# A change to a kernel

A Trainium2 kernel in raw Bass. Each change is traced through the code before it is run; then its result is given, and at the end why.

## The inputs

From the reference program:

~~~python
D_MODEL = 1024
BATCH = 1
SEQ = 512
DEPTH = 2
DEC_BATCH = 1
DEC_SEQ = 256
PAST_LEN = 128
HEAD_DIM = 64
N_ATT_HEADS = 8
N_KV_HEADS = 2
ATT_WIDTH = N_ATT_HEADS * HEAD_DIM
KV_WIDTH = N_KV_HEADS * HEAD_DIM
WINDOW = 128
BLOCK = 128
ROT_DIM = HEAD_DIM // 4
ROPE_THETA = 500000.0
MLSTM_WIDTH = D_MODEL - ATT_WIDTH
N_MLSTM_HEADS = 4
MLSTM_HEAD_DIM = MLSTM_WIDTH // N_MLSTM_HEADS
CHUNK = 128
CONV_WIDTH = 3
MIX_WIDTH = ATT_WIDTH + MLSTM_WIDTH
OFF_AQ = 0
OFF_AK = OFF_AQ + ATT_WIDTH
OFF_AV = OFF_AK + KV_WIDTH
OFF_MQ = OFF_AV + KV_WIDTH
OFF_MK = OFF_MQ + MLSTM_WIDTH
OFF_MV = OFF_MK + MLSTM_WIDTH
OFF_MO = OFF_MV + MLSTM_WIDTH
OFF_G = OFF_MO + MLSTM_WIDTH
N_GATE_COLS = 4 * N_MLSTM_HEADS
IN_WIDTH = OFF_G + N_GATE_COLS
N_MEM = 256
N_X_HEADS = 4
X_HEAD_DIM = D_MODEL // N_X_HEADS
N_EXPERTS = 16
N_GROUPS = 4
EXPERTS_PER_GROUP = N_EXPERTS // N_GROUPS
TOP_K = 2
D_FF_EXPERT = 512
MOE_BLOCK = 128
ALPHA = (2.0 * DEPTH) ** 0.25
BETA = (8.0 * DEPTH) ** -0.25
~~~

The reference program's inputs, by name, type and shape:

~~~text
x_prompt: float32 [1, 512, 1024]
x_sample: float32 [1, 256, 1024]
mem_prompt: float32 [1, 256, 1024]
mem_sample: float32 [1, 256, 1024]
w_in: float32 [2, 1024, 2832]
gate_bias: float32 [2, 16]
conv_w: float32 [2, 3, 1024]
conv_b: float32 [2, 1024]
attn_sink: float32 [2, 8]
attn_norm_g: float32 [2, 512]
mlstm_norm_g: float32 [2, 512]
w_out: float32 [2, 1024, 1024]
ln1_g: float32 [2, 1024]
ln1_b: float32 [2, 1024]
wq_mem: float32 [2, 1024, 1024]
wkv_mem: float32 [2, 1024, 2048]
wo_mem: float32 [2, 1024, 1024]
ln2_g: float32 [2, 1024]
ln2_b: float32 [2, 1024]
router_w: float32 [1024, 16]
router_bias: float32 [16]
w_gate: float32 [2, 16, 1024, 512]
w_up: float32 [2, 16, 1024, 512]
w_down: float32 [2, 16, 512, 1024]
ln3_g: float32 [2, 1024]
ln3_b: float32 [2, 1024]
~~~

## The kernel

This version passes the check below. Parts that the changes do not touch are left out, as marked.

~~~python
from contextlib import ExitStack
import numpy as np
import concourse.bass as bass
from concourse import mybir
F32 = mybir.dt.float32
F32R = mybir.dt.float32r
I32 = mybir.dt.int32
U32 = mybir.dt.uint32
ALU = mybir.AluOpType
ACT = mybir.ActivationFunctionType
AX = mybir.AxisListType
P = 128
DEPTH = 2
D = 1024
KD = D // P
SEQS = (512, 256)
T = sum(SEQS)
NC = T // P
# ... lines 19 to 38 left out
NE = 16
# ... lines 40 to 42 left out
BLOCKS = (2 * T - NE) // P + NE
XBLOCKS = BLOCKS + 2
EXPERT_ROWS = T
EXPERT_BLOCKS = EXPERT_ROWS // P
ID_COLS = 16
ALPHA = (2.0 * DEPTH) ** 0.25
NEG = -1e30
SLOTS = 3
# ... lines 51 to 112 left out
ROUTER_ORDER = ([("wx", 4, 0), ("wx", 4, 1)] + [("x3", c, h) for c in range(4) for h in range(2)] + [("rl", 0), ("wx", 5, 0),
                ("x3", 4, 0), ("x3", 4, 1), ("rl", 1), ("rk", 0), ("wx", 5, 1), ("rk", 1), ("x3", 5, 0), ("x3", 5, 1),
# ... lines 115 to 121 left out
def tile_plan():
# ... lines 123 to 133 left out
    for k in ("gi", "gf", "gs", "kt0", "kt1"):
# ... lines 135 to 174 left out
    for j in range(KD):
        for s in range(2):
            add(("qx", j, s), every)
    add(("sx", 0), (0, 1, 2))
    add(("sx", 1), (0, 1, 2))
    for i in range(12):
# ... lines 181 to 183 left out
        if i % 4 == 3:
            for m in range(4):
                add(("ox", i // 4, m), (3, 4))
            if i // 4:
                for c in (2 * (i // 4) - 2, 2 * (i // 4) - 1):
                    for h in range(2):
                        add(("wx", c, h), (5, 6, 7))
    for key in ROUTER_ORDER:
        add(key, {"wx": (5, 6, 7), "x3": (0, 1, 2), "rl": (4,), "rk": (3,)}[key[0]])
# ... lines 193 to 198 left out
UNITS = [
# ... lines 200 to 202 left out
    ("wv1", ("vm", 3, 1)), ("wq0", ("qx", 3, 1)), ("wq1", ("qx", KD - 1, 1)),
    ("wx0", ("wx", NC - 1, 1)), ("wx1", ("wx", NC - 1, 1)),
]
UNIT = {name: n for n, (name, _) in enumerate(UNITS)}
AHEAD = SLOTS
assert DEPTH == 2 and [name for name, _ in UNITS[:AHEAD]] == ["kvg", "q", "mk"]
def build_program(nc, x_prompt, x_sample, mem_prompt, mem_sample, w_in, gate_bias, conv_w, conv_b, attn_sink,
                  attn_norm_g, mlstm_norm_g, w_out, ln1_g, ln1_b, wq_mem, wkv_mem, wo_mem, ln2_g, ln2_b,
                  router_w, router_bias, w_gate, w_up, w_down, ln3_g, ln3_b, consts, y_prompt, y_sample,
                  stop_after=None):
    x_rows = nc.dram_tensor("x_rows", [T, D], F32).ap()
    slot_tokens = nc.dram_tensor("slot_tokens", [NE * EXPERT_ROWS, ID_COLS], F32).ap()
    slots_y = nc.dram_tensor("slots_y", [BLOCKS * P, D], F32).ap()
    with ExitStack() as ctx:
# ... lines 217 to 222 left out
        def lsem(name):
            s = sem(name)
            layer_sems.append(s)
            return s
# ... lines 227 to 235 left out
        ring = sb("weight_slots", SLOTS * 4096)
        y_t, y_parts = sb_both("mixed", NC * D)
        y = y_t[:, :].rearrange("p (c d) -> p c d", c=NC)
        qx = y_t[:, :].rearrange("p (k t) -> p k t", k=KD)
# ... lines 240 to 254 left out
        block_tokens = sb("block_tokens", ID_COLS)
# ... lines 256 to 259 left out
        def unit_view(name, cols, k=KD):
            s = UNIT[name] % SLOTS
            return ring[:, s * 4096:s * 4096 + k * cols].rearrange("p (k n) -> p k n", k=k)
# ... lines 263 to 305 left out
        NS_ = NC * NE
# ... lines 307 to 310 left out
        r_nb, r_end, r_start, r_slot = rt(NE), rt(NE), rt(NE), rt(NS_)
        r_cmp, r_cmp2 = rt(XBLOCKS * NE), rt(XBLOCKS * NE)
        r_be, r_bei, r_first, r_row = rt(XBLOCKS), rt(XBLOCKS, I32), rt(XBLOCKS), rt(XBLOCKS, I32)
        r_nbi = rt(1, I32)
# ... lines 315 to 322 left out
        x_in = [sem(f"x_loaded{i}") for i in range(3)]
# ... lines 324 to 345 left out
        s_masked = lsem("scores_masked")
        m_ready = lsem("row_max_ready")
        p_ready = lsem("probs_ready")
        cv_exp = lsem("conv_exp_ready")
        cv_used = lsem("conv_exp_used")
        o_exp = lsem("o_exp_ready")
        att_rs = lsem("attention_rms_ready")
        y_att = lsem("attention_half_ready")
        d_exp = lsem("decay_ready")
        d_masked = lsem("decay_masked")
        sw_ready = lsem("weights_ready")
        h_rs = lsem("h_rms_ready")
        y_ml = lsem("mlstm_half_ready")
        ln_var = lsem("ln_variance_ready")
        ln_rstd = lsem("ln_rstd_ready")
        x_ready = lsem("x_ready")
        xm_ready = lsem("cross_max_ready")
        xe_ready = lsem("cross_exp_ready")
        xp_ready = lsem("cross_probs_ready")
        sig_ready = lsem("router_exp_ready")
        mask_ready = lsem("expert_mask_ready")
        ids_loaded = lsem("block_tokens_loaded")
        tokens_loaded = lsem("token_numbers_loaded")
        slots_ready = lsem("slots_ready")
        ids_ready = lsem("block_experts_ready")
        y_ids_ready = lsem("output_slots_ready")
# ... lines 372 to 378 stand in the diff
        d_loaded = lsem("down_weights_loaded")
        xT_filled = lsem("block_xT_filled")
        xT_ready = lsem("block_xT_ready")
        g_filled = lsem("block_gate_filled")
        g_ready = lsem("block_silu_ready")
        u_filled = lsem("block_up_filled")
        ul_filled = lsem("block_up_left_filled")
        hl_done = lsem("block_h_left_ready")
        h_done = lsem("block_h_ready")
        hTl_filled = lsem("block_hT_left_filled")
        hTl_ready = lsem("block_hT_left_ready")
        hT_filled = lsem("block_hT_filled")
        hT_ready = lsem("block_hT_ready")
        y_filled = lsem("block_y_filled")
        yl_ready = lsem("block_y_left_ready")
        yr_ready = lsem("block_y_right_ready")
        y_stored = lsem("block_y_stored")
        all_stored = lsem("all_blocks_stored")
        mem_hi = lsem("memory_high_part_ready")
        w_hi = lsem("weights_high_part_ready")
        w_lo = lsem("weights_low_part_ready")
        ln_gained = lsem("layer_output_times_gain")
        ln_scaled = lsem("layer_output_scaled")
        x_out = lsem("layer_output_ready")
        def tile_filled(eng, key):
            b, use = TILES[key]
            eng.wait_ge(filled[b], use + 1)
# ... lines 406 to 421 left out
        def load_ahead(sp, layer):
# ... lines 423 to 426 left out
            for n, off in ((1, 0), (2, OFF_MK)):
                v = unit_view(UNITS[n][0], 512)
# ... lines 429 to 470 left out
        with nc.Fori(0, DEPTH) as l:
            with nc.Block() as block:
                @block.sync
                def _(sp):
                    def load_unit(name, last, n):
                        s = n % SLOTS
                        tile_filled(sp, UNITS[n - SLOTS][1])
                        if name == "mem":
                            v = ring[:, s * 4096:(s + 1) * 4096].rearrange("p (m d) -> p m d", m=2 * MC)
                            sp.dma_start(v[:, 0:MC, :], mem_prompt[0].rearrange("(m p) d -> p m d", p=P)).then_inc(unit_loaded[s], 16)
                            sp.dma_start(v[:, MC:2 * MC, :], mem_sample[0].rearrange("(m p) d -> p m d", p=P)).then_inc(unit_loaded[s], 16)
                            return
                        w, off = {"mq": (w_in, OFF_MQ), "mv": (w_in, OFF_MV),
                                  "mo": (w_in, OFF_MO), "wo0": (w_out, 0), "wo1": (w_out, 512), "wk0": (wkv_mem, 0),
                                  "wk1": (wkv_mem, 512), "wv0": (wkv_mem, 1024), "wv1": (wkv_mem, 1536),
                                  "wq0": (wq_mem, 0), "wq1": (wq_mem, 512), "wx0": (wo_mem, 0), "wx1": (wo_mem, 512)}[name]
                        src = w[l].rearrange("(k p) n -> p k n", p=P)[:, :, off:off + 512]
                        v = unit_view(name, 512)
                        for h in range(2):
                            sp.dma_start(v[:, 4 * h:4 * h + 4, :], src[:, 4 * h:4 * h + 4, :]).then_inc(unit_loaded[s], 16)
                    for n, (name, last) in enumerate(UNITS[AHEAD:], AHEAD):
                        load_unit(name, last, n)
                        if n == AHEAD + 1:
                            sp.wait_ge(zeros_made, 1)
                            with sp.If(l < 1):
                                each = NE * EXPERT_ROWS * ID_COLS // (P * 512)
                                sp.dma_start(slot_tokens.rearrange("(p r) n -> p (r n)", p=P).rearrange("p (b n) -> p b n", b=each),
                                             zero_rows.unsqueeze(1).broadcast_to([P, each, 512])).then_inc(zeros_stored, 16)
                                for h in range(2):
                                    sp.dma_start(slots_y.rearrange("(b p) d -> p b d", p=P)[:, :, 512 * h:512 * h + 512],
# ... lines 501 to 533 stand in the diff
                        sp.wait_ge(u_filled, n_blocks + 1)
                        sp.wait_ge(y_filled, 2 * n_blocks + 1)
                        load_ahead(sp, nc.s_assert_within(l + 1, 1, DEPTH - 1, skip_runtime_bounds_check_because="only before the last layer"))
                    with sp.If(l > DEPTH - 2):
                        for c in range(NC):
                            out = (y_prompt, y_sample)[SEQ_OF[c]]
                            sp.wait_ge(x_out, c + 1)
                            sp.dma_start(out[0].rearrange("(c p) d -> c p d", p=P)[c - BASE[SEQ_OF[c]]], x[:, c, :]).then_inc(out_stored, 16)
                @block.gpsimd
                def _(pool):
                    nc.gpsimd.memset(va[:, :, :, MD:MD + 1], 1.0).then_inc(ones_made, 1)
                    m = 0
                    for g, (h, s) in enumerate(ML_GROUPS):
                        for sc in range(CHUNKS[s]):
                            for d in range(2):
                                pool.wait_ge(d_exp, m + 1)
                                diag = dec[:, m // 2 % 2, d, 0:P] if d == 0 else dec[:, m // 2 % 2, d, sc * P:(sc + 1) * P]
                                sign = 1 if d == 0 else -1
                                nc.gpsimd.affine_select(out=diag, in_=diag, compare_op=ALU.is_ge, fill=0.0, base=0,
                                                        pattern=[[sign, P]], channel_multiplier=-sign).then_inc(d_masked, 1)
                                m += 1
                    pool.wait_ge(zeros_stored, 48)
                    pool.wait_ge(tokens_loaded, 16)
                    for g, (c0, n) in enumerate(ROUTER_PARTS):
                        pool.wait_ge(slots_ready, g + 1)
                        for c in range(c0, c0 + n):
                            for a in range(2):
                                nc.gpsimd.indirect_dma_start(
# ... lines 562 to 580 stand in the diff
                    pool.wait_ge(all_stored, 1)
                    for c in range(NC):
                        for a in range(2):
                            nc.gpsimd.indirect_dma_start(
                                gath[:, a, c, :], None, slots_y[:, :],
                                bass.IndirectOffsetOnAxis(ap=y_ids[:, a * NC + c:a * NC + c + 1].bitcast(U32), axis=0)).then_inc(gathered[c], 16)
                    pool.wait_ge(ln_rows_loaded[2], 32)
                    for c in range(NC):
                        pool.wait_ge(ln_scaled, c + 1)
                        nc.gpsimd.tensor_tensor(x[:, c, :], x[:, c, :], lnb, ALU.add).then_inc(x_out, 1)
# ... lines 591 to 597 stand in the diff
                    steps = [0]
                    def step(ins):
                        steps[0] += 1
                        ins.then_inc(act_done, 1)
                        act.wait_ge(act_done, steps[0])
                    signals = {}
                    def own(sem_):
                        signals[sem_.name] = signals.get(sem_.name, 0) + 1
                        act.wait_ge(sem_, signals[sem_.name])
                    def rstd(out, var, n, scale, eps):
                        step(nc.scalar.activation(out, var, ACT.Ln, bias=eps, scale=scale))
                        return nc.scalar.activation(out, out, ACT.Exp, scale=-0.5)
                    def drain_copy(key, out, cols, parts=P):
                        tile_filled(act, key)
                        nc.scalar.activation(out, bank_of(key)[0:parts, 0:cols], ACT.Copy).then_inc(drain_sem(key), 1)
                        tile_drained(act, key)
                    act.preload_act_table_set("natural_log_exp_and_others")
                    for dst, src in ((gbias[:, :], gate_bias), (sink[:, :], attn_sink), (gmix[:, 0:ATT], attn_norm_g),
                                     (gmix[:, ATT:D], mlstm_norm_g)):
                        act.dma_start(dst, src[l].partition_broadcast(P)).then_inc(rows_loaded, 16)
                    act.dma_start(z[0:24, 0:P], conv_w[l].rearrange("t (j p) -> (t j) p", p=P)).then_inc(taps_loaded, 16)
                    act.dma_start(z[24:32, 0:P], conv_b[l].rearrange("(j p) -> j p", p=P)).then_inc(taps_loaded, 16)
                    for c in range(NC):
                        tile_filled(act, ("q", c))
                        nc.scalar.activation(y[:, c, 0:ATT].rearrange("p (j t d) -> p t j d", j=GRP, t=NKV),
                                             bank_of(("q", c))[:, :].rearrange("p (t j d) -> p t j d", j=GRP, t=NKV),
                                             ACT.Copy).then_inc(drain_sem(("q", c)), 1)
# ... lines 625 to 627 left out
                    tile_filled(act, ("gs",))
                    step(nc.scalar.activation(rows[:, 0, 512:T], bank_of(("gs",))[0:8, 0:256], ACT.Copy))
                    nc.scalar.activation(rows[:, 1, 512:T], bank_of(("gs",))[0:8, 256:512], ACT.Copy).then_inc(drain_sem(("gs",)), 1)
                    tile_drained(act, ("gs",))
                    tile_drained(act, ("gf",))
                    tile_drained(act, ("gs",))
# ... lines 634 to 637 left out
                    for c in range(NC):
                        key = ("qt", c)
                        tile_filled(act, key)
# ... lines 641 to 646 left out
                    def stream_tile(key):
# ... lines 648 to 656 left out
                        elif key[0] == "v":
                            tile_filled(act, key)
# ... lines 659 to 661 left out
                        else:
                            tile_filled(act, key)
# ... lines 664 to 671 left out
                    for i in range(13):
                        w = slot_tiles(i)
                        if i:
                            n = keys_of(GROUP_ORDER[i - 1][0])[1] * P
                            for j in range(GRP):
                                key = ("pt", i - 1, j)
                                tile_filled(act, key)
# ... lines 679 to 695 left out
                    def drain_turned(key, c, h):
                        tile_filled(act, key)
# ... lines 698 to 701 left out
                    for g in range(10):
                        if g < 8:
                            h, s = ML_GROUPS[g]
                            n = CHUNKS[s]
                            for d in range(2):
                                key = ("rb", g, d)
                                tile_filled(act, key)
# ... lines 709 to 754 left out
                    for k in range(KD):
                        key = ("mt", k)
                        tile_filled(act, key)
# ... lines 758 to 763 left out
                    def split_quarter(q):
# ... lines 765 to 767 left out
                        tile_filled(act, ("wo", NC - 1, 1) if q == 1 else QUARTERS[q - 2][1] if q > 1 else ("mt", KD - 1))
# ... lines 769 to 773 left out
                    for q in range(8):
                        for key in QUARTERS[q]:
                            if key[0] == "km":
                                drain_copy(key, km[:, key[1], :], 512)
                            else:
                                tile_filled(act, key)
# ... lines 780 to 789 left out
                    for j in range(KD):
                        for s in range(2):
                            lo = BASE[s] * P
                            drain_copy(("qx", j, s), qx[:, j, lo:lo + SEQS[s]], SEQS[s])
                    def cross_tail(cp):
                        for m in range(0, 4, 2):
                            key = ("ox", cp, m)
                            tile_filled(act, key)
# ... lines 798 to 804 left out
                    for i in range(12):
                        act.wait_ge(xm_ready, i + 1)
                        key = ("sx", i)
                        if i >= 2:
                            tile_filled(act, ("px", i - 2))
# ... lines 810 to 819 left out
                        if i:
                            c, hp = X_ITEMS[i - 1]
                            key = ("px", i - 1)
                            tile_filled(act, key)
                            if (i - 1) % 4 == 0 and i > 1:
                                tile_filled(act, ("ox", (i - 1) // 4 - 1, 3))
                            nc.scalar.activation(xpt[:, 2 * hp:2 * hp + 2, :, (c % 2) * P:(c % 2 + 1) * P],
                                                 bank_of(key)[:, :].rearrange("p (h m t) -> p h m t", h=2, m=MC),
                                                 ACT.Copy).then_inc(drain_sem(key), 1)
                            tile_drained(act, key)
                        if i and (i - 1) % 4 == 3:
                            cross_tail((i - 1) // 4)
                    c, hp = X_ITEMS[11]
                    key = ("px", 11)
                    tile_filled(act, key)
                    nc.scalar.activation(xpt[:, 2 * hp:2 * hp + 2, :, P:2 * P],
                                         bank_of(key)[:, :].rearrange("p (h m t) -> p h m t", h=2, m=MC),
                                         ACT.Copy).then_inc(drain_sem(key), 1)
                    tile_drained(act, key)
                    cross_tail(2)
                    for key in ROUTER_ORDER:
                        if key[0] == "wx" and key[2] == 1:
                            ln_scale(xl + key[1])
                        elif key[0] == "x3":
                            drain_turned(key, key[1], key[2])
                        elif key[0] == "rl":
                            c0, n = ROUTER_PARTS[key[1]]
                            tile_filled(act, key)
                            nc.scalar.activation(r_s[:, c0 * NE:(c0 + n) * NE], bank_of(key)[:, 0:n * NE], ACT.Exp,
                                                 scale=-1.0).then_inc(drain_sem(key), 1)
                            tile_drained(act, key)
# ... lines 851 to 857 stand in the diff
                    def block_xT():
                        nc.scalar.activation(xbT[:, 0:4, :], banks[0][:, :].rearrange("p (k t) -> p k t", k=4), ACT.Copy)
                        nc.scalar.activation(xbT[:, 4:8, :], banks[1][:, :].rearrange("p (k t) -> p k t", k=4),
                                             ACT.Copy).then_inc(xT_ready, 1)
                        own(xT_ready)
                    act.preload_act_table(ACT.Silu)
                    act.wait_ge(xT_filled, 2)
                    block_xT()
                    with act.Fori(0, n_blocks) as b:
                        act.wait_ge(h_done, b + 1)
                        act.wait_ge(g_filled, b + 2)
                        nc.scalar.activation(gact, banks[2][:, :], ACT.Silu).then_inc(g_ready, 1)
                        act.wait_ge(hTl_filled, b + 1)
                        nc.scalar.activation(hbT[:, 0:2, :], banks[4][:, 0:256].rearrange("p (k t) -> p k t", k=2), ACT.Copy).then_inc(hTl_ready, 1)
                        act.wait_ge(xT_filled, 2 * b + 4)
                        block_xT()
                        act.wait_ge(hT_filled, b + 1)
                        nc.scalar.activation(hbT[:, 2:4, :], banks[3][:, 256:512].rearrange("p (k t) -> p k t", k=2), ACT.Copy).then_inc(hT_ready, 1)
                        act.wait_ge(y_stored, 16 * b + 16)
                        act.wait_ge(y_filled, 2 * b + 2)
                        nc.scalar.activation(yb[:, 0:512], banks[5][:, :], ACT.Copy).then_inc(yl_ready, 1)
                        act.wait_ge(yl_ready, b + 2)
                        act.wait_ge(yr_ready, b + 2)
                        act.dma_start(slots_y.rearrange("(b p) d -> b p d", p=P)[b], yb).then_inc(y_stored, 16)
                    act.preload_act_table_set("natural_log_exp_and_others")
                    for c in range(NC + 1):
                        if c < NC:
# ... lines 885 to 888 left out
                        if c:
                            for h in range(2):
                                key = ("xn", c - 1, h)
                                tile_filled(act, key)
# ... lines 893 to 896 left out
                def _(dve):
                    steps = [0]
                    def step(ins):
                        steps[0] += 1
                        ins.then_inc(dve_done, 1)
                        dve.wait_ge(dve_done, steps[0])
# ... lines 903 to 907 left out
                    def drain_xT(key, c):
                        tile_filled(dve, key)
# ... lines 910 to 914 left out
                    for c in range(NC):
                        key = ("kvg", c)
                        tile_filled(dve, key)
# ... lines 918 to 943 left out
                    for key, lo, n in ((("kt0",), 0, 512), (("kt1",), 512, 256)):
                        tile_filled(dve, key)
                        v.tensor_copy(kT[:, lo:lo + n], bank_of(key)[:, 0:n]).then_inc(drain_sem(key), 1)
                        tile_drained(dve, key)
                    tile_filled(dve, ("cw",))
# ... lines 949 to 954 left out
                    def scans(src_a, src_b, op0, op1, out):
                        for lo, n in ((0, 512), (512, 256)):
                            w = slice(lo, lo + n)
                            v.tensor_tensor_scan(r[2][:, w], src_a[:, w], src_b[:, w], 0.0, op0, op1)
                            back = slice(lo + n - 1, lo - 1 if lo else None, -1)
# ... lines 960 to 977 left out
                    def stream_tile(key):
                        i = STREAM.index(key)
                        if key[0] == "cv":
# ... lines 981 to 984 left out
                            tile_filled(dve, key)
# ... lines 986 to 1002 left out
                    for i in range(13):
# ... lines 1004 to 1009 left out
                        if i < 12:
# ... lines 1011 to 1013 left out
                            if i:
                                tile_filled(dve, ("pt", i - 1, 3))
                            else:
                                tile_filled(dve, ("cw",))
                            for j in range(GRP):
                                key = ("sc", i, j)
                                tile_filled(dve, key)
# ... lines 1021 to 1034 left out
                        if i == 0:
                            key = ("zt",)
                            tile_filled(dve, key)
# ... lines 1038 to 1043 left out
                        if i:
                            c, n = GROUP_ORDER[i - 1]
                            key = ("pv", i - 1)
                            tile_filled(dve, key)
# ... lines 1048 to 1062 left out
                    for g in range(10):
                        if g < 8:
                            h, s = ML_GROUPS[g]
                            n = CHUNKS[s]
                            for sc in range(n):
                                key = ("st", g, sc)
                                tile_filled(dve, key)
# ... lines 1070 to 1081 left out
                        if 1 <= g < 9:
                            gg = g - 1
                            h, s = ML_GROUPS[gg]
                            for t in range(CHUNKS[s]):
                                key = ("nm", gg, t)
                                c = BASE[s] + t
                                tile_filled(dve, key)
# ... lines 1089 to 1126 left out
                    def residual_half(c, name, h):
                        key = (name, c, h)
                        tile_filled(dve, key)
# ... lines 1130 to 1160 left out
                    def cross_max(i):
                        o = X_STATS[i % 3]
                        key = ("sx", i)
                        tile_filled(dve, key)
# ... lines 1165 to 1178 left out
                    for i in range(12):
# ... lines 1180 to 1182 left out
                        if i % 4 == 3:
                            cp = i // 4
                            for mm in (1, 3):
                                key = ("ox", cp, mm)
                                tile_filled(dve, key)
# ... lines 1188 to 1190 left out
                            if cp:
                                for c in (2 * cp - 2, 2 * cp - 1):
                                    residual_ln(NC + c, c, "wx")
# ... lines 1194 to 1234 left out
                    def place(g):
                        c0, n = ROUTER_PARTS[g]
                        key = ("rk", g)
                        slot, m_, t1 = part(r_slot, c0, n), part(r_m, c0, n), r_t1[:, 0:n * NE]
                        sa, sb_ = r_slots[:, c0:c0 + n], r_slots[:, NC + c0:NC + c0 + n]
                        tile_filled(dve, key)
                        if g == 2:
                            v.tensor_copy(r_end, bank_of(key)[:, NE:2 * NE])
                        v.tensor_tensor(by_chunk(slot, n), by_chunk(bank_of(key)[:, 0:n * NE], n),
                                        to_chunks(cst[:, C_BASE:C_BASE + NE], n), ALU.add).then_inc(drain_sem(key), 1)
                        tile_drained(dve, key)
                        step(v.tensor_tensor(t1, slot, m_, ALU.mult))
                        step(v.tensor_reduce(sb_, by_chunk(t1, n), AX.X, ALU.max))
                        v.tensor_copy(slot_ids[:, NC + c0:NC + c0 + n], sb_)
                        step(v.scalar_tensor_tensor(out=t1, in0=slot, scalar=FAR, in1=m_, op0=ALU.subtract, op1=ALU.mult))
                        step(v.tensor_reduce(sa, by_chunk(t1, n), AX.X, ALU.min))
                        step(v.tensor_scalar(sa, sa, FAR, None, ALU.add))
                        v.tensor_copy(slot_ids[:, c0:c0 + n], sa).then_inc(slots_ready, 1)
                        own(slots_ready)
                    residual_ln(NC + 4, 4, "wx")
                    choose(0)
                    residual_half(5, "wx", 0)
                    choose(1)
                    place(0)
                    residual_half(5, "wx", 1)
                    tile_drained(dve, ("wx", 5, 0))
                    tile_drained(dve, ("wx", 5, 1))
                    ln_stats(NC + 5, 5)
                    ln_apply(NC + 5, 5)
                    place(1)
                    choose(2)
                    place(2)
                    cmp_ = r_cmp[:, 0:NE * NC].rearrange("p (e j) -> p e j", e=NE)
# ... lines 1268 to 1273 stand in the diff
                    shape = [P, XBLOCKS, NE]
                    block = cst[:, C_IOTA:C_IOTA + XBLOCKS]
                    v.tensor_tensor(cmp_, block.unsqueeze(2).broadcast_to(shape), r_end.unsqueeze(1).broadcast_to(shape), ALU.is_ge)
                    step(v.tensor_tensor(cmp2, block.unsqueeze(2).broadcast_to(shape),
                                         r_start.unsqueeze(1).broadcast_to(shape), ALU.is_ge))
                    v.tensor_reduce(r_be, cmp_, AX.X, ALU.add)
                    step(v.tensor_tensor(cmp2, cmp2, r_start.unsqueeze(1).broadcast_to(shape), ALU.mult))
                    v.tensor_scalar(r_be, r_be, float(NE - 1), None, ALU.min)
                    step(v.tensor_reduce(r_first, cmp2, AX.X, ALU.max))
                    step(v.tensor_tensor(r_first, block, r_first, ALU.subtract))
                    step(v.tensor_scalar(r_first, r_first, float(EXPERT_BLOCKS - 1), None, ALU.min))
                    v.tensor_copy(r_bei, r_be)
                    v.scalar_tensor_tensor(out=r_row, in0=r_be, scalar=float(EXPERT_BLOCKS), in1=r_first, op0=ALU.mult, op1=ALU.add)
                    v.tensor_copy(r_nbi, r_end[:, NE - 1:NE]).then_inc(ids_ready, 1)
                    own(ids_ready)
                    sa, sb_ = r_slots[:, 0:NC], r_slots[:, NC:2 * NC]
                    step(v.scalar_tensor_tensor(out=r_move, in0=r_start, scalar=float(P), in1=cst[:, C_BASE:C_BASE + NE],
                                                op0=ALU.mult, op1=ALU.subtract))
                    step(v.tensor_tensor(by_chunk(r_slot, NC), by_chunk(r_slot, NC), to_chunks(r_move, NC), ALU.add))
                    step(v.tensor_tensor(r_t1, r_slot, r_m, ALU.mult))
                    step(v.tensor_reduce(sb_, by_chunk(r_t1, NC), AX.X, ALU.max))
                    v.tensor_copy(y_ids[:, NC:2 * NC], sb_)
                    step(v.scalar_tensor_tensor(out=r_t1, in0=r_slot, scalar=FAR, in1=r_m, op0=ALU.subtract, op1=ALU.mult))
                    step(v.tensor_reduce(sa, by_chunk(r_t1, NC), AX.X, ALU.min))
                    step(v.tensor_scalar(sa, sa, FAR, None, ALU.add))
                    v.tensor_copy(y_ids[:, 0:NC], sa).then_inc(y_ids_ready, 1)
                    own(y_ids_ready)
                    step(v.tensor_tensor(r_w, r_s, r_m, ALU.mult))
                    step(v.tensor_reduce(r_sum, by_chunk(r_w, NC), AX.X, ALU.add))
                    step(v.reciprocal(r_sum, r_sum))
                    step(v.tensor_tensor(by_chunk(r_w, NC), by_chunk(r_w, NC), r_sum.unsqueeze(2).broadcast_to([P, NC, NE]), ALU.mult))
                    for a, s_ in ((0, sa), (1, sb_)):
                        step(v.tensor_tensor(by_chunk(r_t1, NC), by_chunk(r_slot, NC), s_.unsqueeze(2).broadcast_to([P, NC, NE]), ALU.is_equal))
                        step(v.tensor_tensor(r_t1, r_t1, r_w, ALU.mult))
                        step(v.tensor_reduce(gw[:, a * NC:(a + 1) * NC], by_chunk(r_t1, NC), AX.X, ALU.add))
                    dve.wait_ge(x_saved, 16 * NC)
# ... lines 1310 to 1316 stand in the diff
                        dve.wait_ge(g_ready, b + 2)
                        dve.wait_ge(ul_filled, b + 1)
                        v.tensor_tensor(hb[:, 0:256], gact[:, 0:256], banks[3][:, 0:256], ALU.mult).then_inc(hl_done, 1)
                        dve.wait_ge(u_filled, b + 2)
                        v.tensor_tensor(hb[:, 256:512], gact[:, 256:512], banks[7][:, 0:256], ALU.mult).then_inc(h_done, 1)
                        dve.wait_ge(y_stored, 16 * b + 16)
                        dve.wait_ge(y_filled, 2 * b + 3)
                        v.tensor_copy(yb[:, 512:D], banks[6][:, :]).then_inc(yr_ready, 1)
                    dve.wait_ge(ln_rows_loaded[2], 32)
                    for c in range(NC):
                        dve.wait_ge(gathered[c], l * 32 + 32)
                        xc = x[:, c, :]
                        for a in range(2):
                            step(v.scalar_tensor_tensor(out=xc, in0=gath[:, a, c, :], scalar=gw[:, a * NC + c:a * NC + c + 1],
                                                        in1=xc, op0=ALU.mult, op1=ALU.add))
                        if c >= 2:
                            dve.wait_ge(ln_scaled, c - 1)
                        ln_stats(2 * NC + c, c)
                        o = 40 + 2 * (c % 2)
                        v.scalar_tensor_tensor(out=xc, in0=xc, scalar=st[:, o:o + 1], in1=lng,
                                               op0=ALU.subtract, op1=ALU.mult).then_inc(ln_gained, 1)
                @block.tensor
                def _(pe):
                    def take(key):
                        b, use = TILES[key]
                        if use:
                            pe.wait_ge(drained[b], use)
# ... lines 1344 to 1363 left out
                    wv = unit_view("kvg", 272)
                    for c in range(NC):
                        product(("kvg", c), 272, lambda k: xT[:, k, c * P:(c + 1) * P], lambda k: wv[:, k, :])
                    unit_ready("q")
                    wv = unit_view("q", 512)
                    for c in range(NC):
                        product(("q", c), 512, lambda k: xT[:, k, c * P:(c + 1) * P], lambda k: wv[:, k, :])
# ... lines 1371 to 1378 left out
                    ps = take(("gs",))
# ... lines 1380 to 1383 left out
                    done(ins, ("gs",))
# ... lines 1385 to 1397 left out
                    def turn_gates():
                        pe.wait_ge(z_ready, 2)
                        ps = take(("zt",))
                        for a, row in ((0, 4), (1, 5)):
                            for c in range(NC):
                                o = a * 48 + c * 8
                                ins = pe.transpose(ps[:, o:o + 8], rows[:, row, c * P:(c + 1) * P], ident[0:8, 0:8])
# ... lines 1405 to 1421 left out
                    for i in range(13):
# ... lines 1423 to 1431 left out
                        if i < 12:
                            c, n = GROUP_ORDER[i]
                            k0, nb, _ = keys_of(c)
                            hp = slice(n * HD, (n + 1) * HD)
# ... lines 1436 to 1499 left out
                    mem = ring[:, s_ * 4096:(s_ + 1) * 4096].rearrange("p (m d) -> p m d", m=2 * MC)
# ... lines 1501 to 1545 left out
                    for j in range(KD):
# ... lines 1547 to 1549 left out
                        for s in range(2):
                            lo = BASE[s] * P
                            product(("qx", j, s), SEQS[s], lambda k: w[:, k, (j % 4) * P:(j % 4 + 1) * P],
                                    lambda k: xT[:, k, lo:lo + SEQS[s]])
                    tile_drained(pe, ("qx", KD - 1, 0))
                    tile_drained(pe, ("qx", KD - 1, 1))
                    def cross_scores(i):
# ... lines 1557 to 1560 left out
                        for h in range(2):
                            for k in range(2):
                                j = 2 * (2 * hp + h) + k
                                ins = pe.matmul(ps[:, h * NMEM:(h + 1) * NMEM], qx[:, j, c * P:(c + 1) * P],
# ... lines 1565 to 1567 left out
                    def cross_half(c, h):
                        product(("wx", c, h), 512, lambda k: xT[:, k, c * P:(c + 1) * P], lambda k: w2[h][:, k, :])
# ... lines 1570 to 1608 left out
                    for key in ROUTER_ORDER:
                        if key[0] == "wx":
# ... lines 1611 to 1617 left out
                            ps = take(key)
                            for c in range(c0, c0 + n):
                                for h in range(2):
                                    tile_drained(pe, ("x3", c, h))
                                for k in range(KD):
                                    ins = pe.matmul(ps[:, (c - c0) * NE:(c - c0 + 1) * NE], xT[:, k, c * P:(c + 1) * P], rw[:, k, :],
                                                    start=(k == 0), stop=(k == KD - 1))
                            done(ins, key)
                        else:
                            g = key[1]
                            c0, n = ROUTER_PARTS[g]
                            pe.wait_ge(mask_ready, g + 1)
                            ps = take(key)
                            for c in range(c0, c0 + n):
                                out = ps[:, (c - c0) * NE:(c - c0 + 1) * NE]
                                if g == 0:
                                    ins = pe.matmul(out, strict, mask(c), start=True, stop=(c == 0))
                                    for q in range(c):
                                        ins = pe.matmul(out, ones, mask(q), start=False, stop=(q == c - 1))
                                else:
                                    before = r_before[:, (g - 1) * NE:g * NE]
                                    pe.matmul(out, strict, mask(c), start=True, stop=False)
                                    ins = pe.matmul(out, ones, before, start=False, stop=True)
                            if g == 2:
                                out = ps[:, NE:2 * NE]
                                pe.matmul(out, ones, before, start=True, stop=False)
# ... lines 1644 to 1650 stand in the diff
                    for bk in range(8):
                        pe.wait_ge(drained[bk], USES_BEFORE_EXPERTS[bk])
                    def turn_block():
                        for h in range(2):
                            for k in range(4):
                                q = 4 * h + k
                                ins = pe.transpose(banks[h][:, k * P:(k + 1) * P], xb[:, q * P:(q + 1) * P], ident)
                            ins.then_inc(xT_filled, 1)
                    wg = ring[:, 2 * 4096:3 * 4096].rearrange("p (k n) -> p k n", k=KD)
                    wu = ring[:, 0:4096].rearrange("p (k n) -> p k n", k=KD)
                    wd = ring[:, 4096:2 * 4096].rearrange("p (k n) -> p k n", k=4)
                    pe.wait_ge(x_loaded, 16)
                    turn_block()
                    with pe.Fori(0, n_blocks) as b:
                        pe.wait_ge(xT_ready, b + 1)
                        pe.wait_ge(g_loaded, 16 * b + 16)
                        pe.wait_ge(g_ready, b + 1)
                        for k in range(KD):
                            ins = pe.matmul(banks[2][:, :], xbT[:, k, :], wg[:, k, :], start=(k == 0), stop=(k == KD - 1))
                        ins.then_inc(g_filled, 1)
                        pe.wait_ge(u_loaded, 16 * b + 16)
                        pe.wait_ge(h_done, b + 1)
                        for h, bank, signal in ((0, 3, ul_filled), (1, 7, u_filled)):
                            for k in range(KD):
                                ins = pe.matmul(banks[bank][:, 0:256], xbT[:, k, :], wu[:, k, 256 * h:256 * h + 256],
                                                start=(k == 0), stop=(k == KD - 1))
                            ins.then_inc(signal, 1)
# ... lines 1678 to 1681 left out
                        pe.wait_ge(x_loaded, 16 * b + 32)
# ... lines 1683 to 1687 left out
                        pe.wait_ge(d_loaded, 16 * b + 16)
# ... lines 1689 to 1709 left out
_INS = ["x_prompt", "x_sample", "mem_prompt", "mem_sample", "w_in", "gate_bias", "conv_w", "conv_b", "attn_sink",
        "attn_norm_g", "mlstm_norm_g", "w_out", "ln1_g", "ln1_b", "wq_mem", "wkv_mem", "wo_mem", "ln2_g", "ln2_b",
        "router_w", "router_bias", "w_gate", "w_up", "w_down", "ln3_g", "ln3_b"]
# ... lines 1713 to 1727 left out
~~~

## The check

Each version is built for the chip and then run in the instruction-level simulator with its race detector on. The run must end, and the outputs must be finite and agree with the reference within bounds. A version can fail by a data race, a semaphore race, a deadlock, NaN or inf, wrong values, a read of memory that it has not written, or a refusal by the build. The simulator fills memory that was never written with NaN and refuses most reads of bytes that still belong to an earlier tile. The race detector takes semaphore waits and drains, with what follows from them, as order. Queue order serves between TensorE's matmuls and transposes, except in the row-tile case below; on another engine it does not order a compute instruction's write after an earlier compute instruction's read, whatever the distance. It also counts as data races, when nothing orders them, two engines on one PSUM bank and 32-partition quadrant, reads included; two matmuls from different row tiles of one tiling mode into one bank and quadrant; and two Pool instructions in which different Q7 cores both read or both write the same 16 partitions, the cores being counted from each operand's start partition. A wait on an engine's compute instruction covers its earlier compute instructions. Most reads of SBUF or PSUM bytes last written under another tensor's name are refused, padding included.

## Change 1, to the kernel above

~~~diff
--- before.py
+++ after.py
@@ -372,7 +372,6 @@
         scattered = lsem("slots_scattered")
         x_saved = lsem("x_rows_saved")
         gather_turn = lsem("block_gather_turn")
-        load_turn = lsem("block_tokens_turn")
         x_loaded = lsem("block_x_loaded")
         g_loaded = lsem("gate_weights_loaded")
         u_loaded = lsem("up_weights_loaded")
@@ -501,33 +500,31 @@
                                                  zero_rows.unsqueeze(1).broadcast_to([P, BLOCKS, 512])).then_inc(zeros_stored, 16)
                     tile_filled(sp, ("rb", 7, 1))
                     sp.dma_start(rrow[:, 0:NC * ID_COLS], consts[:, C_ALL:C_ROWS]).then_inc(tokens_loaded, 16)
-                    for c in range(NC):
+                    def load_experts(w, e, slot, k, signal):
+                        wv = ring[:, slot * 4096:(slot + 1) * 4096].rearrange("p (k n) -> p k n", k=k)
+                        sp.dma_start(wv, w[l, e].rearrange("(k p) n -> p k n", p=P)).then_inc(signal, 16)
+                    gs, us, ds = 2, 0, 1
+                    tile_filled(sp, ("qx", KD - 1, 1))
+                    load_experts(w_gate, 0, gs, KD, g_loaded)
+                    def save_x(c):
                         sp.wait_ge(x_ready, NC + c + 1)
                         sp.dma_start(x_rows[c * P:(c + 1) * P, :], x[:, c, :]).then_inc(x_saved, 16)
+                    for c in range(NC - 1):
+                        save_x(c)
+                    tile_filled(sp, ("wx", NC - 1, 1))
+                    load_experts(w_up, 0, us, KD, u_loaded)
+                    load_experts(w_down, 0, ds, 4, d_loaded)
+                    save_x(NC - 1)
                     sp.wait_ge(ids_ready, 1)
-                    n_blocks = sp.value_load(r_nbi[0:1, 0:1], min_val=1, max_val=BLOCKS)
-                    tile_filled(sp, UNITS[-1][1])
-                    sp.wait_ge(scattered, 16 * 2 * NC)
-                    by_block = slot_tokens.rearrange("(b p) n -> b p n", p=P)
-                    def load_tokens(at):
-                        row = sp.value_load(r_row[0:1, at], min_val=0, max_val=NE * EXPERT_BLOCKS - 1)
-                        sp.dma_start(block_tokens[:, :], by_block[row, :, :]).then_inc(ids_loaded, 16)
-                    load_tokens(slice(0, 1))
-                    gs, us, ds = 2, 0, 1
-                    with sp.Fori(0, n_blocks) as b:
+                    n_blocks = sp.value_load(r_nbi[0:1, 0:1], min_val=NE, max_val=BLOCKS)
+                    with sp.Fori(1, n_blocks) as b:
                         e = sp.value_load(r_bei[0:1, bass.ds(b, 1)], min_val=0, max_val=NE - 1)
-                        sp.wait_ge(x_loaded, 16 * b + 16)
-                        sp.sem_inc(load_turn, 1)
-                        load_tokens(bass.ds(b + 1, 1))
-                        wv = ring[:, gs * 4096:(gs + 1) * 4096].rearrange("p (k n) -> p k n", k=KD)
                         sp.wait_ge(g_filled, b + 1)
-                        sp.dma_start(wv, w_gate[l, e].rearrange("(k p) n -> p k n", p=P)).then_inc(g_loaded, 16)
-                        wv = ring[:, us * 4096:(us + 1) * 4096].rearrange("p (k n) -> p k n", k=KD)
+                        load_experts(w_gate, e, gs, KD, g_loaded)
                         sp.wait_ge(u_filled, b + 1)
-                        sp.dma_start(wv, w_up[l, e].rearrange("(k p) n -> p k n", p=P)).then_inc(u_loaded, 16)
-                        wv = ring[:, ds * 4096:(ds + 1) * 4096].rearrange("p (k n) -> p k n", k=4)
+                        load_experts(w_up, e, us, KD, u_loaded)
                         sp.wait_ge(y_filled, 2 * b + 1)
-                        sp.dma_start(wv, w_down[l, e].rearrange("(k p) n -> p k n", p=P)).then_inc(d_loaded, 16)
+                        load_experts(w_down, e, ds, 4, d_loaded)
                     with sp.If(l < DEPTH - 1):
                         sp.wait_ge(ln_gained, 2)
                         sp.wait_ge(g_filled, n_blocks + 1)
@@ -562,19 +559,27 @@
                                     slot_tokens[:, :], bass.IndirectOffsetOnAxis(ap=slot_ids[:, a * NC + c:a * NC + c + 1].bitcast(U32), axis=0),
                                     tokens[:, c, :], None).then_inc(scattered, 16)
                     pool.wait_ge(ids_ready, 1)
-                    n_blocks = pool.value_load(r_nbi[0:1, 0:1], min_val=1, max_val=BLOCKS)
+                    n_blocks = pool.value_load(r_nbi[0:1, 0:1], min_val=NE, max_val=BLOCKS)
+                    by_block = slot_tokens.rearrange("(b p) n -> b p n", p=P)
+                    def load_tokens(at):
+                        row = pool.value_load(r_row[0:1, at], min_val=0, max_val=NE * EXPERT_BLOCKS - 1)
+                        nc.gpsimd.dma_start(block_tokens[:, :], by_block[row, :, :]).then_inc(ids_loaded, 16)
                     def gather_block():
                         nc.gpsimd.indirect_dma_start(
                             xb, None, x_rows[:, :],
                             bass.IndirectOffsetOnAxis(ap=block_tokens[:, 0:1].bitcast(U32), axis=0)).then_inc(x_loaded, 16)
+                    pool.wait_ge(scattered, 16 * 2 * NC)
+                    load_tokens(slice(0, 1))
                     pool.wait_ge(x_saved, 16 * NC)
                     pool.wait_ge(ids_loaded, 16)
                     gather_block()
+                    load_tokens(slice(1, 2))
                     with pool.Fori(0, n_blocks) as b:
                         pool.wait_ge(xT_filled, 2 * b + 2)
                         pool.wait_ge(ids_loaded, 16 * b + 32)
                         pool.sem_inc(gather_turn, 1)
                         gather_block()
+                        load_tokens(bass.ds(b + 2, 1))
                     pool.wait_ge(y_ids_ready, 1)
                     pool.wait_ge(y_stored, 16 * n_blocks + 16)
                     pool.sem_inc(all_stored, 1)
@@ -591,7 +596,7 @@
                     for c in range(NC):
                         pool.wait_ge(gathered[c], l * 32 + 32)
                     pool.sem_inc(gather_turn, 1)
-                    for s in (scattered, x_loaded):
+                    for s in (scattered, x_loaded, ids_loaded):
                         nc.gpsimd.dma_reset(range(s.num, s.num + 1))
                 @block.scalar
                 def _(act):
@@ -851,7 +856,7 @@
                     act.wait_ge(x_ready, 2 * NC)
                     load_ln(2, ln3_g, ln3_b)
                     act.wait_ge(ids_ready, 1)
-                    n_blocks = act.value_load(r_nbi[0:1, 0:1], min_val=1, max_val=BLOCKS)
+                    n_blocks = act.value_load(r_nbi[0:1, 0:1], min_val=NE, max_val=BLOCKS)
                     act.sem_inc(g_ready, 1)
                     act.sem_inc(yl_ready, 1)
                     act.sem_inc(y_stored, 16)
@@ -1268,6 +1273,7 @@
                     step(v.tensor_tensor(cmp_, r_end.unsqueeze(2).broadcast_to([P, NE, NC]),
                                          cst[:, C_STEP:C_STEP + NC].unsqueeze(1).broadcast_to([P, NE, NC]), ALU.is_gt))
                     step(v.tensor_reduce(r_nb, cmp_, AX.X, ALU.add))
+                    step(v.tensor_scalar(r_nb, r_nb, 1.0, None, ALU.max))
                     step(v.tensor_tensor_scan(r_end, cst[:, C_ONES:C_ONES + NE], r_nb, 0.0, ALU.mult, ALU.add))
                     step(v.tensor_tensor(r_start, r_end, r_nb, ALU.subtract))
                     cmp_, cmp2 = (a[:, :].rearrange("p (b e) -> p b e", e=NE) for a in (r_cmp, r_cmp2))
@@ -1310,7 +1316,7 @@
                     for c in range(NC):
                         step(v.tensor_scalar(x[:, c, :], x[:, c, :], ALPHA, None, ALU.mult))
                     dve.wait_ge(ids_ready, 1)
-                    n_blocks = dve.value_load(r_nbi[0:1, 0:1], min_val=1, max_val=BLOCKS)
+                    n_blocks = dve.value_load(r_nbi[0:1, 0:1], min_val=NE, max_val=BLOCKS)
                     dve.sem_inc(h_done, 1)
                     dve.sem_inc(yr_ready, 1)
                     with dve.Fori(0, n_blocks) as b:
@@ -1644,7 +1650,7 @@
                                 ins = pe.matmul(out, ones, mask(NC - 1), start=False, stop=True)
                             done(ins, key)
                     pe.wait_ge(ids_ready, 1)
-                    n_blocks = pe.value_load(r_nbi[0:1, 0:1], min_val=1, max_val=BLOCKS)
+                    n_blocks = pe.value_load(r_nbi[0:1, 0:1], min_val=NE, max_val=BLOCKS)
                     pe.sem_inc(g_filled, 1)
                     pe.sem_inc(u_filled, 1)
                     pe.sem_inc(y_filled, 1)
~~~

### Trace

1. The diff, hunk by hunk.
- Hunk 1 removes the semaphore `load_turn`.
- Hunk 2 (SP) adds `load_experts`. Expert 0 is loaded early into ring slots 2, 0 and 1 (`g_loaded`, `u_loaded`, `d_loaded`), between the `save_x` stores. The loop becomes `Fori(1, n_blocks)`. `load_tokens`, `sp.wait_ge(scattered, 16 * 2 * NC)`, `sp.wait_ge(x_loaded, 16 * b + 16)` and `sp.sem_inc(load_turn, 1)` leave SP.
- Hunk 3 (Pool) takes over `load_tokens`, which reads `r_row` and `slot_tokens`, writes `block_tokens` and increments `ids_loaded`. It is called for index 0, index 1 and `b + 2`.
- Hunk 4 adds `ids_loaded` to the `dma_reset` list.
- Hunk 5 (ACT) sets `min_val=NE`.
- Hunk 6 (DVE) adds `max(r_nb, 1.0)`.
- Hunks 7 and 8 (DVE, PE) set `min_val=NE`.

2. Numbers. T = 768 and NC = 6. BLOCKS = (1536 − 16) // 128 + 16 = 11 + 16 = 27, XBLOCKS = 29, EXPERT_BLOCKS = 6. `block_tokens` is a single buffer of 16 columns with no second slot.

3. Block counts. With the clamp each of the 16 experts has at least one block, so `n_blocks` ≥ 16 and `min_val=NE` holds. Can the clamp exceed 27? An expert with n tokens takes max(1, ceil(n/128)) blocks. With no empty expert the extra blocks number at most (1536 − 16) // 128 = 11. With empty experts the bound is the sum of floor((n − 1)/128) over the others, at most 1535 // 128 = 11. The total stays at 27 or below. `r_end[0]` ≥ 1 makes `r_be[0]` = 0, so block 0 belongs to expert 0, which matches the early loads. The new DVE instruction sits inside `step(...)` between two other `step` calls, so both neighbours are ordered by `dve_done`.

4. Early gate load into slot 2. The last four units are `wq0`, `wq1`, `wx0`, `wx1`. The middle of `UNITS` is left out, so the slot numbers cannot be computed from the printed lines. With three slots, `wq0` and `wx1` share one slot, and `wq1` and `wx0` hold the other two. The waits ahead of the early loads are `tile_filled(sp, ("qx", KD - 1, 1))`, the last reader of `wq1`, and `tile_filled(sp, ("wx", NC - 1, 1))`, the last reader of `wx1`, which TensorE issues after the last reader of `wx0`. They are right if `wq1` lies in slot 2, which this step leaves open.

5. SP loop counts. PE adds 1 to `g_filled`, `u_filled` and `y_filled` before its loop. At b = 1, `g_filled` ≥ 2 means block 0's gate matmuls are complete, `u_filled` ≥ 2 covers the up matmuls, and `y_filled` ≥ 3 covers both down halves. The loads total one early load plus `n_blocks − 1` in the loop. PE waits `g_loaded` ≥ 16b + 16: 16 at b = 0, and 16·`n_blocks` at the last trip. Both are met, and each later increment follows PE's previous wait through `g_filled`.

6. Pool before its loop, in order:
- `pool.wait_ge(scattered, 192)`.
- `load_tokens(slice(0, 1))`: a DMA writes `block_tokens`, and `ids_loaded` goes to 16.
- `pool.wait_ge(x_saved, 96)` and `pool.wait_ge(ids_loaded, 16)`.
- `gather_block()`: an indirect DMA reads `block_tokens[:, 0:1]` as offsets and increments `x_loaded` on completion.
- `load_tokens(slice(1, 2))`: a DMA writes `block_tokens[:, :]`.

The first load is ordered before gather 0 by the `ids_loaded` wait, and the scatter into `slot_tokens` is ordered before it by the `scattered` wait.

7. Does anything order the second load's write after gather 0's read of `block_tokens`? Between the two lines stands only the `value_load` of `r_row[0:1, 1:2]` inside `load_tokens`, which waits on no semaphore. The old code had exactly this order on SP: `sp.wait_ge(x_loaded, 16 * b + 16)` before `load_tokens(bass.ds(b + 1, 1))`. That wait was removed with the SP block and has no counterpart on Pool, where `x_loaded` is incremented but never waited on in the printed lines. The check states that on an engine other than TensorE queue order does not order a compute instruction's write after an earlier compute instruction's read; these two are DMAs. The Trainium skill, "DMA: Bandwidth & Descriptors", says that the completion semaphore is the ordering available between DMAs, and that sharing a queue or engine does not replace it. Whether the offsets are consumed when descriptors are generated, before the next instruction starts, the Trainium skill does not say. The two accesses to column 0 of `block_tokens` therefore have no wait between them: a write after a read, unordered.

8. The Pool loop.
- b = 0: it waits `xT_filled` ≥ 2 and `ids_loaded` ≥ 32, then issues gather 1 and at once load 2.
- b = 8: it waits 18 and 160, then issues gather 9 and load 10.
- Last trip with `n_blocks` = 27, b = 26: it waits 54 and 448, then issues gather 27 and load 28.

The wait `xT_filled` ≥ 2b + 2 follows PE's wait on `x_loaded` for gather b, so it covers gather b and the reads of `xb`. It does not cover gather b + 1, which is issued after it and directly before load b + 2. The same unordered pair recurs on every trip. Index 28 is the last of the 29 entries of `r_row`, so it is in range.

9. `ids_loaded`. Load 1 is issued after the wait for 16, and load b + 2 after the wait for 16b + 32, so each wait can be met by one set of increments only. The final load, number `n_blocks + 1`, brings the count to 16·`n_blocks` + 32. The highest wait is 16·`n_blocks` + 16, so no printed line waits for that last load. It is then unordered against `dma_reset` of `ids_loaded` at the end of the layer, and against load 0 of the next layer. How layer semaphores are cleared is left out. This is a second possible fault, reached only after all expert blocks of layer 0.

10. Legality and contents. A plain DMA from GpSimd between DRAM and SBUF, F32 on both sides, needs no cast and touches no PSUM. `r_row` is written by DVE before the `tensor_copy` that increments `ids_ready`, and a wait on that instruction covers the earlier one; Pool waits on `ids_ready` before its first `value_load`. An empty expert's block reads `slot_tokens` rows that were zeroed in layer 0, or that hold valid token numbers later, so the gather stays inside `x_rows`. One semaphore is freed and no buffer grows.

11. Weighing. The counts of steps 3, 5 and 8 close and show no deadlock. The slot question of step 4 rests on lines left out and carries no verdict. The pair in step 7 is executed on every schedule, in layer 0, before the Pool loop starts: gather 0 reads `block_tokens` and `load_tokens(slice(1, 2))` writes it with no `x_loaded` wait between. It comes ahead of the unawaited last load of step 9. The forecast is a data race on `block_tokens`.

Verdict before the run: it fails with a data race (chance of passing: 9 in 100).

### Result

The version failed with a data race.

~~~text
RaceCondition: Single-core race (core 0)
WRITE(block_tokens) without proper synchronization with prior op READ(block_tokens) that updates block_x_loaded to 16, but this WRITE only waited on block_x_loaded >= 0. The current op is SDMA packets on SWDGE queue 0 (qPoolDynamic) engines 0,1,2,3,4,5,6,7,8,9,10,11,12,13,14,15 (#14 on engine 0).
Prior Instruction I-590 :  PL DMACopy out=[dt.float32@x_transposed_set:[[6144, 128], [1, 1024]]] in=[dt.float32@x_rows_set:[[1024, 768], [1, 1024]], dt.uint32@block_tokens_set:[[16, 128], [1, 1]], R[Pool_last_index_588]] queue=qPoolDynamic mode=Copy oob_is_err=True cce_op=AluOpType.bypass single_packet=False ant_dge_precooked=False  update:S[block_x_loaded]+=16
Current Instruction I-604 :  PL DMACopy out=[dt.float32@block_tokens_set:[[16, 128], [1, 16]], R64[Pool_bcreg0_lo:Pool_bcreg0_hi]] in=[dt.float32@slot_tokens_set:R[Pool_tmp_602][[16, 128], [1, 16]], R64[Pool_bcreg0_lo:Pool_bcreg0_hi]] queue=qPoolDynamic mode=Copy oob_is_err=True cce_op=AluOpType.bypass single_packet=False ant_dge_precooked=False  update:S[block_tokens_loaded]+=16
~~~

## Trying a fix

Steps 7 and 8 found this fault: I-590 is gather 0 reading `block_tokens`, I-604 a token load waiting on `block_x_loaded` >= 0, where 16 is needed. A repair supplies that wait before load 1 and each `b + 2`, and awaits the last load named in step 9.

~~~diff
--- before.py
+++ after.py
@@ -574,4 +574,5 @@
                     pool.wait_ge(ids_loaded, 16)
                     gather_block()
+                    pool.wait_ge(x_loaded, 16)
                     load_tokens(slice(1, 2))
                     with pool.Fori(0, n_blocks) as b:
@@ -580,5 +581,8 @@
                         pool.sem_inc(gather_turn, 1)
                         gather_block()
+                        pool.wait_ge(x_loaded, 16 * b + 32)
+                        pool.sem_inc(gather_turn, 1)
                         load_tokens(bass.ds(b + 2, 1))
+                    pool.wait_ge(ids_loaded, 16 * n_blocks + 32)
                     pool.wait_ge(y_ids_ready, 1)
                     pool.wait_ge(y_stored, 16 * n_blocks + 16)
~~~

Gather b + 1 brings `x_loaded` to 16b + 32, so each load now follows the read of its buffer. The n_blocks + 2 loads bring `ids_loaded` to 16·n_blocks + 32, awaited before `dma_reset`. Every wait counts DMAs already issued, so no deadlock follows. The added `gather_turn` increments keep the old wait-and-signal form; a left-out use of that count, or a hidden fault in the early weight loads, is the remaining risk, and a small one. Chance of passing: 82 in 100.

The patched version passed the check.

The run confirms that the waits on `x_loaded` clear the reported race and that no other fault shows; the patched version was not run on a chip. The patch cures the fault. It gives up the overlap of a gather with the next token load. The final `ids_loaded` wait and the added `gather_turn` increment are not proven necessary; the increment was not tested alone. The early expert loads stay.

## Why change 1 failed

The deciding rule is the one that step 7 cites from the Trainium skill, "DMA: Bandwidth & Descriptors": between DMAs the ordering available is the completion semaphore, and sharing a queue or engine does not replace it. Within one ring a later packet's write does come after an earlier packet's read, but the report names SDMA packets for the write alone, not for the gather's read of `block_tokens`. Before the change, SP's `sp.wait_ge(x_loaded, 16 * b + 16)` stood ahead of the next load. Harm on a chip is unsettled and was not run.

The trace in hindsight. Step 7 decided it, and the loop waits close the recurring pair of step 8, which the failing run stopped too early to report.

Step 1 misplaces one load: the early gate load stands before every `save_x` store, and only the up and down loads stand between them.

Step 4 rested on left-out `UNITS` lines. The patched version keeps those early loads and passes, so the checker accepts their slot waits.

Step 9 is not borne out by any run where it calls the last load unordered. It overlooked the printed `pool.wait_ge(gathered[c], l * 32 + 32)` ahead of `dma_reset`. That line waits on gathers which Pool issues after the load, and it likely supplies the order. The patched version adds a direct `ids_loaded` wait as well, so its pass does not show whether that wait was needed.

To carry over. When a load into a single index buffer moves to the queue of the indirect DMA that reads it, check that a wait which covers that DMA's completion still stands between its read and the next load, both before the loop and inside it.
